# A change to a kernel

A Trainium2 kernel in Tile. Each change is traced through the code before it is run; then its result is given, and at the end why.

## The inputs

From the reference program:

~~~python
D_MODEL = 1024
BATCH = 1
SEQ = 256
DEPTH = 2
GRID_W = 64
CTX_LEN = 256
BRANCH_W = 512
N_BRANCH = 3
ML_HEADS = 4
ML_DH = 128
ML_W = ML_HEADS * ML_DH
ML_CHUNK = 64
ML_CONV = 3
DF_HEADS = 4
DF_DQK = 64
DF_DV = 128
DF_W = DF_HEADS * DF_DV
DF_QBLOCK = 128
ROPE_BASE = 10000.0
NA_HEADS = 8
NA_DH = 64
NA_W = NA_HEADS * NA_DH
NA_KH = 8
NA_KW = 16
NA_KBW = 2 * NA_KW
D_FF = 2816
EPS = 1e-6
IN_SIZES = (ML_W, ML_W, ML_W, ML_W, 4 * ML_HEADS,
            2 * DF_HEADS * DF_DQK, 2 * DF_HEADS * DF_DQK, DF_W,
            NA_W, NA_W, NA_W,
            N_BRANCH * D_MODEL)
D_IN = sum(IN_SIZES)
kernel_name = "hybrid_mlstm_diffattn_natten_macaron_dit"
_drawn_inputs = setup_inputs
def setup_inputs(seed: int = 0) -> dict:
    key = jax.random.key(seed)
    ks = jax.random.split(key, 24)
    D = D_MODEL
    def nrm(k, shape, s):
        return jax.random.normal(k, shape, jnp.float32) * s
    ib = nrm(ks[12], (DEPTH, 2, 1, ML_HEADS), 0.1)
    fb = 3.0 + 3.0 * jax.random.uniform(ks[13], (DEPTH, 2, 1, ML_HEADS), jnp.float32)
    return {
        'x': nrm(ks[0], (BATCH, SEQ, D), 1.0),
        'c': nrm(ks[1], (BATCH, D), 1.0),
        'ctx': nrm(ks[2], (BATCH, CTX_LEN, D), 1.0),
        'c_ctx': nrm(ks[3], (D,), 1.0),
        'w_ada': nrm(ks[4], (DEPTH, D, 9 * D), D ** -0.5),
        'b_ada': nrm(ks[5], (DEPTH, 9 * D), 0.02),
        'norm_g': 1.0 + nrm(ks[6], (DEPTH, 3, D), 0.05),
        'ffn_w1': nrm(ks[7], (DEPTH, 2, D, 2 * D_FF), D ** -0.5),
        'ffn_w2': nrm(ks[8], (DEPTH, 2, D_FF, D), D_FF ** -0.5),
        'w_in': nrm(ks[9], (DEPTH, D, D_IN), D ** -0.5),
        'ml_conv_w': nrm(ks[10], (DEPTH, ML_CONV, 2 * ML_W), ML_CONV ** -0.5),
        'ml_conv_b': nrm(ks[11], (DEPTH, 2 * ML_W), 0.02),
        'ml_gate_b': jnp.concatenate([ib, fb], axis=2).reshape(DEPTH, 4 * ML_HEADS),
        'ml_norm_g': 1.0 + nrm(ks[14], (DEPTH, ML_W), 0.05),
        'df_lambda': nrm(ks[15], (DEPTH, 4, DF_DQK), 0.1),
        'df_norm_g': 1.0 + nrm(ks[16], (DEPTH, DF_W), 0.05),
        'na_rel_bias': nrm(ks[17], (DEPTH, NA_HEADS, 2 * NA_KH - 1, 2 * NA_KW - 1), 0.1),
        'w_branch': nrm(ks[18], (DEPTH, N_BRANCH, BRANCH_W, D), BRANCH_W ** -0.5),
        'w_out': nrm(ks[19], (DEPTH, D, D), D ** -0.5),
        'final_g': 1.0 + nrm(ks[20], (D,), 0.05),
    }
def setup_inputs(seed=0):
    import zlib
    import numpy as np
    out = dict(_drawn_inputs(seed))
    spreads = {}
    factors = {'ml_conv_b': 8.0,
     'ml_norm_g': 4.601,
     'df_lambda': 8.0,
     'df_norm_g': 3.489,
     'na_rel_bias': 8.0}
    for name, (base, spread) in spreads.items():
        noise = np.random.default_rng([zlib.crc32(name.encode()), seed]).standard_normal(out[name].shape)
        drawn = base * np.exp(spread * noise) if base else spread * noise
        out[name] = __import__('jax').numpy.asarray(drawn.astype(out[name].dtype))
    for name, factor in factors.items():
        out[name] = (out[name] * factor).astype(out[name].dtype)
    return out
~~~

## The kernel

This version passes the check below. Parts that the changes do not touch are left out, as marked.

~~~python
import math
from contextlib import ExitStack, nullcontext
import numpy as np
import concourse.bass as bass
import concourse.tile as tile
from concourse import mybir
from concourse._compat import with_exitstack
F32 = mybir.dt.float32
F32R = mybir.dt.float32r
AF = mybir.ActivationFunctionType
ALU = mybir.AluOpType
AX = mybir.AxisListType
P = 128
D = 1024
KC = D // P
L = 2
FF = 2816
NF = FF // P
NCTX = 256
NLAT = 256
T = NCTX + NLAT
NT = T // P
EPS = 1e-6
HML = 4
HDF = 4
HNA = 8
SLICES = (slice(0, NCTX), slice(NCTX, T))
W2CUT = (0, 8, 15, 22)
TILE_G = 52
MASKED = -1.0e30
UB = 3
TB = 18
AHEAD = 400
AHEAD_A = 150
class Beside:
    def __init__(self):
        self.now, self.timed, self.count = [], [], 0
    def add(self, gen, steps, ticks):
        self.now.append([gen, steps / max(ticks, 1), 0.0])
    def at(self, gen, ticks):
        self.timed.append([gen, [self.count + t for t in ticks]])
    def tick(self):
        self.count += 1
        for e in list(self.timed):
            while e[1] and e[1][0] <= self.count:
                e[1].pop(0)
                next(e[0], None)
            if not e[1]:
                self.timed.remove(e)
        for e in list(self.now):
            e[2] += e[1]
            while e[2] >= 1.0:
                e[2] -= 1.0
                if next(e[0], "end") == "end":
                    self.now.remove(e)
                    break
    def drain(self, gen=None):
        for e in self.now + self.timed:
            if gen is None or e[0] is gen:
                for _ in e[0]:
                    pass
                (self.now if e in self.now else self.timed).remove(e)
@with_exitstack
def tile_backbone(ctx: ExitStack, tc: tile.TileContext, I, out: bass.AP):
    nc = tc.nc
    mm = nc.tensor.matmul
    ctx.enter_context(tc.manual_schedule(engines={mybir.EngineType.PE}))
    cp = ctx.enter_context(tc.tile_pool(name="cp", bufs=1))
    wp = ctx.enter_context(tc.tile_pool(name="wp", bufs=3))
    hp = ctx.enter_context(tc.tile_pool(name="hp", bufs=1))
    np_ = ctx.enter_context(tc.tile_pool(name="np", bufs=2))
    ps = ctx.enter_context(tc.tile_pool(name="ps", bufs=8, space=bass.MemoryType.PSUM))
    beside = Beside()
    tick = beside.tick
    def psum():
        return ps.tile([P, 512], F32, tag="p", name="p")
    def const(name, shape, eng=None):
        t = cp.tile(shape, F32, name="c_" + name)
        (eng or nc.scalar).dma_start(out=t, in_=I[name])
        return t
    cT = const("cT", [P, KC, 2])
    b_ada = const("b_ada", [P, L, 9, KC])
    norm_g = const("norm_g", [P, L, 3, KC])
    ident = const("ident", [P, P])
    x = cp.tile([P, KC, T], F32, name="x")
    for dt in range(KC):
        nc.scalar.dma_start(out=x[:, dt, :], in_=I["xT"][:, dt, :])
    ones = cp.tile([P, P], F32, name="ones")
    nc.gpsimd.memset(ones, 1.0)
    half = cp.tile([P, 8], F32, name="half")
    nc.gpsimd.memset(half, -0.5)
    modT = [cp.tile([P, 9, 2, KC], F32, name=f"modT{l}") for l in range(L)]
    amod = [cp.tile([P, 3, 2, KC], F32, name=f"amod{l}") for l in range(L)]
    gmod = [cp.tile([P, 3, 2, KC], F32, name=f"gmod{l}") for l in range(L)]
    sc = cp.tile([P, KC, 32], F32, name="sc")
    nc.gpsimd.memset(sc, 0.0)
    pick = cp.tile([P, 2, 32], F32, name="pick")
    nc.gpsimd.memset(pick, 0.0)
    for t in range(2):
        nc.gpsimd.memset(pick[:, t, t:t + 1], 1.0)
    th = cp.tile([P, KC, 2], F32, name="cth")
    nc.scalar.activation(th, cT, AF.Tanh, scale=0.5)
    nc.vector.scalar_tensor_tensor(th, th, 1.0, cT, ALU.add, ALU.mult)
    nc.vector.tensor_scalar_mul(sc[:, :, 0:2], th, 0.5)
    def ada_rows(l, mod, kc):
        raw = wp.tile([P, 1024], F32, tag="raw", name="raw", bufs=4)
        nc.sync.dma_start(out=raw, in_=I["w_ada"][l, kc * P:(kc + 1) * P, mod * D:(mod + 1) * D])
        return raw
    def ada_first(l, mod):
        pa = psum()
        for kc in range(KC):
            raw = ada_rows(l, mod, kc)
            for j in range(4):
                mm(pa[32 * j:32 * j + 32, 0:256], sc[:, kc, :], raw[:, j * 256:(j + 1) * 256],
                   start=kc == 0, stop=kc == KC - 1)
            yield
        yield from ada_end(l, mod, pa)
    def ada(l, mods, pool):
        for mod in mods:
            acc = [pool.tile([P, 1024], F32, tag=tag, name="acc") for tag in ("whi", "wlo")]
            for kc in range(KC):
                raw = ada_rows(l, mod, kc)
                for t in range(2):
                    if kc == 0:
                        nc.vector.tensor_scalar_mul(acc[t], raw, sc[:, kc, t:t + 1])
                    else:
                        nc.vector.scalar_tensor_tensor(acc[t], raw, sc[:, kc, t:t + 1], acc[t], ALU.mult, ALU.add)
                yield
            yield
            pa = psum()
            for t in range(2):
                for j in range(4):
                    mm(pa[32 * j:32 * j + 32, 0:256], pick[:, t, :], acc[t][:, j * 256:(j + 1) * 256],
                       start=t == 0, stop=t == 1)
            yield from ada_end(l, mod, pa)
    def ada_end(l, mod, pa):
        rows = np_.tile([P, 256], F32, tag="rows", name="rows", bufs=1)
        nc.scalar.copy(rows, pa[:, 0:256])
        yield
        pt = psum()
        for q in range(2):
            nc.tensor.transpose(pt[:, q * P:(q + 1) * P], rows[:, q * P:(q + 1) * P], ident)
        v = pt[:, 0:256].rearrange("p (q j c) -> p j q c", q=2, j=4)
        for cls in range(2):
            nc.vector.tensor_tensor(
                modT[l][:, mod, cls, :].rearrange("p (j q) -> p j q", j=4), v[:, :, :, cls],
                b_ada[:, l, mod, :].rearrange("p (j q) -> p j q", j=4), ALU.add)
        which, what = divmod(mod, 3)
        if what == 1:
            for cls in range(2):
                nc.vector.scalar_tensor_tensor(amod[l][:, which, cls, :], modT[l][:, mod, cls, :], 1.0,
                                               norm_g[:, l, which, :], ALU.add, ALU.mult)
        elif what == 2:
            nc.vector.tensor_scalar_mul(gmod[l][:, which], modT[l][:, mod], 0.5 if which == 1 else 0.25)
    def split(hi, lo, src):
        nc.scalar.copy(hi, src)
        nc.vector.tensor_sub(lo, src, hi.bitcast(F32))
    def weights(src, n=1024, extra=None, soon=False):
        raw = wp.tile([P, 1024], F32, tag="raw", name="raw", bufs=4)
        nc.sync.dma_start(out=raw[:, :n], in_=src)
        hi = (extra or wp).tile([P, 1024], F32R, tag="whi", name="whi")
        lo = (extra or wp).tile([P, 1024], F32R, tag="wlo", name="wlo")
        with tc.high_priority(offset=AHEAD) if soon else nullcontext():
            split(hi[:, :n], lo[:, :n], raw[:, :n])
        return hi, lo
    def three(dst, w, wat, a, aat, start, stop):
        mm(dst, w[0][:, wat], a[1][:, aat[0], aat[1]], start=start, stop=False)
        mm(dst, w[0][:, wat], a[0][:, aat[0], aat[1]], start=False, stop=False)
        mm(dst, w[1][:, wat], a[0][:, aat[0], aat[1]], start=False, stop=stop)
    def dense(pt, w, k0, a, at, first, last, n=KC):
        for k in range(n):
            three(pt[:, at], w, slice(k * P, (k + 1) * P), a, (k0 + k, at), first and k == 0, last and k == n - 1)
            tick()
    def split_pair(name):
        return (hp.tile([P, KC, T], F32R, tag="hhi", name="hhi"),
                hp.tile([P, KC, T], F32R, tag="hlo", name="hlo"))
    ssq = cp.tile([P, T], F32, name="ssq")
    def square_sum(dt, cs):
        if dt == 0:
            nc.scalar.activation(ssq[:, cs], x[:, dt, cs], AF.Square)
            return
        sq = np_.tile([P, 256], F32, tag="sq", name="sq", bufs=2)
        nc.scalar.activation(sq, x[:, dt, cs], AF.Square)
        nc.vector.tensor_tensor(ssq[:, cs], ssq[:, cs], sq, ALU.add)
    def rstd_rows(cs):
        n = (cs.stop - cs.start) // P
        p1 = psum()
        for t in range(n):
            mm(p1[:, t:t + 1], ssq[:, cs.start + t * P:cs.start + (t + 1) * P], ones[:, 0:1], start=True, stop=True)
        r = np_.tile([P, 4], F32, tag="r", name="r")
        dg = np_.tile([P, 2, P], F32, tag="dg", name="dg", bufs=1)
        with tc.high_priority(offset=AHEAD):
            nc.vector.tensor_scalar(r[:, :n], p1[:, :n], 1.0 / D, EPS, ALU.mult, ALU.add)
            nc.gpsimd.tensor_tensor(r[:, :n], r[:, :n], half[:, :n], ALU.pow)
            for t in range(n):
                nc.vector.tensor_scalar_mul(dg[:, t, :], ident, r[:, t:t + 1])
        yield
        p2 = psum()
        for t in range(n):
            mm(p2[:, t * P:(t + 1) * P], ones, dg[:, t, :], start=True, stop=True)
        yield p2
    def norm_mod(l, which, h, cls, scaled=None):
        cs = SLICES[cls]
        rows = rstd_rows(cs)
        yield next(rows)
        rb = next(rows)
        yield
        us = []
        def scale(kc):
            u = scaled[:, kc, cs] if scaled else np_.tile([P, 256], F32, tag="u", name="u", bufs=UB)
            nc.vector.scalar_tensor_tensor(u, x[:, kc, cs], amod[l][:, which, cls, kc:kc + 1], rb[:, 0:256],
                                           ALU.mult, ALU.mult)
            us.append(u)
        if scaled:
            for kc in range(KC):
                scale(kc)
            yield
        for kc in range(KC):
            if not scaled:
                scale(kc)
            shift = modT[l][:, 3 * which, cls, kc:kc + 1]
            nc.scalar.activation(h[0][:, kc, cs], us[kc], AF.Identity, bias=shift)
            nc.vector.scalar_tensor_tensor(h[1][:, kc, cs], us[kc], shift, h[0][:, kc, cs].bitcast(F32),
                                           ALU.add, ALU.subtract)
        yield
    def residual(l, which, dt, pt, cls, nxt):
        cs = SLICES[cls]
        with tc.high_priority(offset=AHEAD) if dt >= KC - 2 else nullcontext():
            nc.vector.scalar_tensor_tensor(x[:, dt, cs], pt[:, cs], gmod[l][:, which, cls, dt:dt + 1],
                                           x[:, dt, cs], ALU.mult, ALU.add)
            if nxt:
                square_sum(dt, cs)
    def norm_begin(l, which, h, before):
        if before is None:
            with tc.tile_pool(name="first", bufs=1) as fp:
                scaled = fp.tile([P, KC, T], F32, name="scaled")
                g, g1 = (norm_mod(l, which, h, c, scaled) for c in (0, 1))
                vec = ada_first(l, 3 * which)
                for f in (g, g1, vec, vec, vec, vec, g, g1, g, g1):
                    next(f)
                for _ in vec:
                    pass
                next(g)
                next(g1)
            return g1
        g, g1 = norm_mod(l, which, h, 0), norm_mod(l, which, h, 1)
        beside.at(g, (5, 12, 12, 12))
        for k in range(3):
            before(k)
        beside.drain(g)
        return g1
    stack = {}
    def open_pool(name):
        e = stack["pool"] = ExitStack()
        return e.enter_context(tc.tile_pool(name=name, bufs=1, reuse_waits="tile"))
    def close_pool():
        stack.pop("pool").close()
    late = {}
    def load_late():
        if late:
            return
        def load(name, shape):
            t = late[name] = cp.tile(shape, F32, name="c_" + name)
            tc.keep_in_program_order(nc.sync.dma_start(out=t, in_=I[name]))
            return t
        nsel0 = load("nsel", [P, 64])
        for name, shape in (("tri", [P, 2, P]), ("cosT", [P, 256]), ("sinT", [P, 256]), ("nmask", [P, 64]),
                            ("final_g", [P, KC])):
            load(name, shape)
        nsel = late["nselr"] = cp.tile([P, 64], F32R, name="nselr")
        nc.vector.tensor_copy(nsel, nsel0)
        nlam = late["nlam"] = cp.tile([P, L], F32, name="nlam")
        lv = wp.tile([P, 1024], F32, tag="raw", name="lv", bufs=4)[:, 0:L * 256].rearrange(
            "p (l v d) -> p l v d", l=L, v=4)
        tc.keep_in_program_order(
            nc.sync.dma_start(out=lv, in_=I["df_lam"].unsqueeze(0).to_broadcast([P, L, 4, 64])))
        nc.vector.tensor_tensor(lv[:, :, 0::2, :], lv[:, :, 0::2, :], lv[:, :, 1::2, :], ALU.mult)
        ls = cp.tile([P, L, 2], F32, name="ls")
        nc.vector.tensor_reduce(out=ls, in_=lv[:, :, 0::2, :], axis=AX.X, op=ALU.add)
        nc.scalar.activation(ls, ls, AF.Exp)
        for l in range(L):
            li = 0.8 - 0.6 * math.exp(-0.3 * l)
            nc.vector.tensor_sub(nlam[:, l:l + 1], ls[:, l, 1:2], ls[:, l, 0:1])
            nc.vector.tensor_scalar_add(nlam[:, l:l + 1], nlam[:, l:l + 1], -li)
    def ada_all(vectors, pool):
        for l, m in vectors:
            yield from ada(l, (m,), pool)
    def ffn(l, i, classes, out_classes_next, before, vectors):
        which = 2 * i
        cs = slice(SLICES[classes[0]].start, SLICES[classes[-1]].stop)
        both = len(classes) == 2
        h = split_pair("h")
        w1 = I["w1"][l, i]
        w2 = I["w2"][l, i]
        gen = None
        if both:
            gen = norm_begin(l, which, h, before)
        else:
            for _ in norm_mod(l, which, h, classes[0]):
                pass
        pool = open_pool(f"ff{l}{i}")
        ghi = pool.tile([P, NF, T], F32R, name="ghi")
        glo = pool.tile([P, NF, T], F32R, name="glo")
        def act(j, pa, pb):
            g = pool.tile([P, T], F32, tag="g", name="g", bufs=1)[:, cs]
            nc.scalar.activation(g, pa[:, cs], AF.Tanh, scale=0.5)
            nc.vector.scalar_tensor_tensor(g, g, 1.0, pa[:, cs], ALU.add, ALU.mult)
            nc.vector.tensor_tensor(g, g, pb[:, cs], ALU.mult)
            split(ghi[:, j, cs], glo[:, j, cs], g)
        def w1_unit(k, **kw):
            return weights(w1[k], **kw)
        if both:
            ws = [w1_unit(k, extra=pool if k == 3 else None, soon=k < 2) for k in range(4)]
            pts = [psum() for _ in range(4)]
            beside.at(gen, (5, 12, 12, 12))
            for cls in (0, 1):
                if cls:
                    beside.drain(gen)
                at = SLICES[cls]
                for k in (0, 2):
                    for kc in range(KC):
                        for n in (k, k + 1):
                            three(pts[n][:, at], ws[n], slice(kc * P, (kc + 1) * P), h, (kc, at), kc == 0, kc == KC - 1)
                            tick()
                    if cls == 1:
                        act(k // 2, pts[k], pts[k + 1])
        load_late()
        beside.add(ada_all(vectors, pool), 10 * len(vectors), 480 if both else 300)
        for j in range(2 if both else 0, NF):
            pts = []
            for k in (2 * j, 2 * j + 1):
                w = w1_unit(k)
                pts.append(psum())
                dense(pts[-1], w, 0, h, cs, True, True)
            act(j, *pts)
        g = (ghi, glo)
        cuts = list(zip(W2CUT, W2CUT[1:]))
        def unit(dt, u, extra=None):
            a, b = cuts[u]
            return weights(w2[dt][:, a * P:b * P], (b - a) * P, extra)
        def run(pt, w, u, at):
            a, b = cuts[u]
            dense(pt, w, a, g, at, a == 0, b == NF, b - a)
        def whole(dt):
            pt = psum()
            for u in range(len(cuts)):
                run(pt, unit(dt, u), u, cs)
            for cls in classes:
                residual(l, which, dt, pt, cls, cls in out_classes_next)
        if not both:
            for dt in range(KC):
                whole(dt)
            beside.drain()
            close_pool()
            return None
        for dt in range(KC - 2):
            whole(dt)
        beside.drain()
        p6, p6t, p7 = psum(), psum(), psum()
        for u in range(2):
            w = unit(6, u)
            run(p6, w, u, SLICES[0])
            run(p6t, w, u, SLICES[1])
        w6 = unit(6, 2, pool)
        c, t = SLICES
        run(p6, w6, 2, c)
        residual(l, which, 6, p6, 0, 0 in out_classes_next)
        w7 = [unit(7, u) for u in range(3)]
        for u in range(3):
            run(p7, w7[u], u, c)
        residual(l, which, 7, p7, 0, 0 in out_classes_next)
        def end(k):
            run(p7, w7[k], k, t)
            if k == 2:
                residual(l, which, 7, p7, 1, 1 in out_classes_next)
                run(p6t, w6, 2, t)
                residual(l, which, 6, p6t, 1, 1 in out_classes_next)
                close_pool()
        return end
    def mixers(l, before):
        full = l < L - 1
        c0 = 0 if full else NCTX
# ... lines 383 to 393 left out
        def small(shape, tag, bufs=2):
            return mp.tile(shape, F32, tag=tag, name=tag, bufs=bufs)
        def t2k(name):
            return mp.tile([P, T], F32, tag="t2k", name=name, bufs=TB)
        def loaded(name, shape, src):
            t = mp.tile(shape, F32, name=name)
            nc.scalar.dma_start(out=t, in_=src)
            return t
# ... lines 402 to 406 left out
        def proj(tile_i, cs):
            w = weights(wf[tile_i])
            pt = psum()
            dense(pt, w, 0, h, cs, True, True)
            return pt
        def v_part(pts, w, u, ts):
            for k2 in range(2):
                kc = 2 * u + k2
                wat = slice(k2 * 512, (k2 + 1) * 512)
                for t in ts:
                    at = slice(t * P, (t + 1) * P)
                    mm(pts[t], h[0][:, kc, at], w[1][:, wat], start=kc == 0, stop=False)
                    mm(pts[t], h[0][:, kc, at], w[0][:, wat], start=False, stop=False)
                    mm(pts[t], h[1][:, kc, at], w[0][:, wat], start=False, stop=kc == KC - 1)
                    tick()
        def proj_v(vi):
            pts = [psum() for _ in range(NT)]
            for u in range(4):
                v_part(pts, weights(wv[vi, u]), u, range(NT))
            return pts
        def v_tile(name, ones_too=False):
            v = mp.tile([P, NT, HML, 132], F32, tag="v", name=name, bufs=2)
            if ones_too:
                nc.gpsimd.memset(v[:, :, :, 128:132], 1.0)
            return v
        def pow_rstd(ss, n):
            nc.vector.tensor_scalar(ss, ss, 1.0 / n, EPS, ALU.mult, ALU.add)
            nc.gpsimd.tensor_tensor(ss, ss, half[:, 0:4], ALU.pow)
        def transposed(tiles):
            pt = psum()
            for k, a in enumerate(tiles):
                nc.tensor.transpose(pt[:, k * P:(k + 1) * P], a, ident)
            return pt
        def later(gen, n):
            for _ in range(n):
                yield
            yield from gen
        def spread(products, aux=None, steps=1, ticks=1):
            if aux:
                beside.add(aux, steps, ticks)
            for f in products:
                f()
            if aux:
                beside.drain(aux)
        ysum = mp.tile([P, KC, T], F32, name="ysum")
        def gate(i, dt, tag="tg"):
            pg = proj(28 + i * KC + dt, qc)
            t = t2k("tg2") if tag == "t2k" else mp.tile([P, T], F32, tag="tg", name="tg", bufs=2)
            nc.scalar.activation(t[:, qc], pg[:, qc], AF.Tanh, scale=0.5)
            return t
        def branch(i, d2, oT, tgs, y=None):
            w = weights(I["wb"][l, i, d2])
            for k2 in range(2):
# ... lines 460 to 470 left out
                if y:
                    split(y[0][:, dt, qc], y[1][:, dt, qc], ysum[:, dt, qc])
        def merge(i, d2, oT, between=None):
            tgs = [gate(i, 2 * d2 + k2) for k2 in range(2)]
            if between:
                between()
            branch(i, d2, oT[0], tgs)
        def out_pair():
            return (mp.tile([P, 4, T], F32R, tag="ohi", name="ohi", bufs=1),
                    mp.tile([P, 4, T], F32R, tag="olo", name="olo", bufs=1))
# ... lines 481 to 497 left out
        for t, pt in enumerate(pv1):
# ... lines 499 to 505 left out
        def rev(a):
            return a.rearrange("p (s t) -> p s t", s=2)[:, :, ::-1]
        def fwd(a):
            return a.rearrange("p (s t) -> p s t", s=2)
# ... lines 510 to 514 left out
        def scan(a, op):
            b = t2k("scan")
            d = 1
            while d < T:
                nc.vector.tensor_copy(b[0:64, 0:d], a[0:64, 0:d])
                nc.vector.tensor_tensor(b[0:64, d:T], a[0:64, d:T], a[0:64, 0:T - d], op)
                a, b = b, (a if d > 1 else t2k("scan2"))
                d *= 2
            return a
# ... lines 524 to 531 left out
        mt2 = mp.tile([P, T], F32R, name="mt2")
# ... lines 533 to 540 left out
        ztT = mp.tile([P, NT, 4, HML], F32, name="ztT")
        em = mp.tile([P, NT, 2, HML], F32, name="em")
        def gates_done():
            pz = transposed([zt[:, t * P:(t + 1) * P] for t in range(NT)])
            nc.vector.tensor_copy(ztT, pz.rearrange("p (t g c) -> p t g c", t=NT, g=4)[:, :, :, 0:HML])
            nc.scalar.activation(em, ztT[:, :, 2:4, :], AF.Exp, scale=-1.0)
# ... lines 547 to 563 left out
        def ml_qk(hd):
            qk[hd] = (conv_silu(proj(hd, qc), hd, qc), conv_silu(proj(4 + hd, allc), 4 + hd, allc))
# ... lines 566 to 570 left out
        hs = {b: mp.tile([P, HML, P], F32, tag="hs", name="hs", bufs=4) for b in qts}
        hss = {b: mp.tile([P, 4], F32, tag="hss", name="hss", bufs=4) for b in qts}
        qscale = 0.25 * 128 ** -0.5
        def in_runs(bs):
            runs = []
            for b in bs:
                if runs and runs[-1][1] == b:
                    runs[-1][1] = b + 1
                else:
                    runs.append([b, b + 1])
            return [slice(b0 * P, b1 * P) for b0, b1 in runs]
# ... lines 582 to 635 left out
        def normed(hs, hss):
            for b in qts:
                pow_rstd(hss[b], P)
                nc.vector.tensor_tensor(hs[b], hs[b], hss[b].unsqueeze(2).to_broadcast([P, HML, P]), ALU.mult)
        def ml_out(oT):
            tos = []
            for hd in range(HML):
                po = proj(8 + hd, qc)
                to = t2k("to")
                nc.scalar.activation(to[:, qc], po[:, qc], AF.Tanh, scale=0.5)
                tos.append(to)
            for hd, to in enumerate(tos):
                pt = transposed([hs[b][:, hd, :] for b in qts])
                v = t2k("ov")[:, qc]
                nc.vector.tensor_scalar_mul(v, pt[:, 0:nq], mg[:, hd:hd + 1])
                nc.vector.scalar_tensor_tensor(v, to[:, qc], 1.0, v, ALU.add, ALU.mult)
                split(oT[0][:, hd, qc], oT[1][:, hd, qc], v)
        def t2r(name):
            return mp.tile([P, T], F32R, tag="t2k", name=name, bufs=TB)
        def halves(pt, cs, key):
            two = [t2r("st") for _ in range(2)]
            rest = t2r("rest") if key else None
            for j, t in enumerate(two):
                own, other = slice(64 * j, 64 * j + 64), slice(64 - 64 * j, 128 - 64 * j)
                nc.scalar.copy(t[own, cs], pt[own, cs])
                if key:
                    nc.scalar.copy(t[other, cs], pt[own, cs])
                nc.vector.tensor_sub((rest[own, cs] if key else t[other, cs]), pt[own, cs], t[own, cs].bitcast(F32))
            return two + [rest] if key else two
        def qk_scores(pS, q, k, j, bb, nk):
            own = slice(64 * j, 64 * j + 64)
            mm(pS[:, 0:nk], q[j][own, bb], k[2][own, 0:nk], start=True, stop=False)
            mm(pS[:, 0:nk], q[j][:, bb], k[j][:, 0:nk], start=False, stop=True)
        def rope(pt):
            lat = SLICES[1]
            t = mp.tile([P, 256], F32, tag="rt", name="rt", bufs=1)
            for g in range(4):
                nc.scalar.copy(t[32 * g:32 * g + 32], pt[32 * (g ^ 1):32 * (g ^ 1) + 32, lat])
            nc.vector.tensor_tensor(t, t, sinT, ALU.mult)
            nc.vector.tensor_tensor(pt[:, lat], pt[:, lat], cosT, ALU.mult)
            nc.vector.tensor_tensor(pt[:, lat], pt[:, lat], t, ALU.add)
        def df_qk(hd):
            got = []
            for ti, cs in ((12 + hd, qc), (16 + hd, allc)):
                pt = proj(ti, cs)
                rope(pt)
                got.append(halves(pt, cs, ti >= 16))
            qk[hd] = got
        ds, dss = {}, {}
        def piped(stages, items):
            state = {}
            for step in range(len(items) + len(stages) - 1):
                for s, f in enumerate(stages):
                    n = step - s
                    if 0 <= n < len(items):
                        with tc.high_priority(offset=AHEAD_A):
                            state[n] = f(items[n], state.get(n))
                        yield
        def df_head(hd):
            q, k = qk.pop(hd)
            def scores(b, _):
                bb = slice(b * P, (b + 1) * P)
                nk = T if b >= 2 else NCTX
                es = []
                mx = small([P, 2], "dmx", 4)
                sm = small([P, 2], "dsm", 4)
                pSs = [psum(), psum()]
                for j in range(2):
                    qk_scores(pSs[j], q, k, j, bb, nk)
                for j, pS in enumerate(pSs):
                    nc.vector.reduce_max(out=mx[:, j:j + 1], in_=pS[:, 0:nk], axis=AX.X)
                    nc.vector.tensor_scalar_mul(mx[:, j:j + 1], mx[:, j:j + 1], -0.125)
                    e = t2k("de")
                    nc.scalar.activation(e[:, 0:nk], pS[:, 0:nk], AF.Exp, bias=mx[:, j:j + 1], scale=0.125,
                                         accum_out=sm[:, j:j + 1])
                    es.append(e)
                nc.vector.reciprocal(sm, sm)
                nc.vector.tensor_tensor(sm[:, 1:2], sm[:, 1:2], nlam[:, l:l + 1], ALU.mult)
                nc.vector.tensor_scalar_mul(es[0][:, 0:nk], es[0][:, 0:nk], sm[:, 0:1])
                nc.vector.scalar_tensor_tensor(es[0][:, 0:nk], es[1][:, 0:nk], sm[:, 1:2], es[0][:, 0:nk],
                                               ALU.mult, ALU.add)
                return es
            def turned(b, es):
                nk = T if b >= 2 else NCTX
                p, pT = es
                pt = transposed([p[:, a * P:(a + 1) * P] for a in range(nk // P)])
                nc.scalar.copy(pT[:, 0:nk], pt[:, 0:nk])
                return pT
            def read(b, pT):
                nk = T if b >= 2 else NCTX
                po = psum()
                for a in range(nk // P):
                    mm(po[:, 0:P], pT[:, a * P:(a + 1) * P], vdv[:, a, hd * P:(hd + 1) * P],
                       start=a == 0, stop=a == nk // P - 1)
                junk = small([P, P], "junk", 1)
                nc.scalar.activation(junk, po[:, 0:P], AF.Square, accum_out=dss[b][:, hd:hd + 1])
                nc.vector.tensor_copy(ds[b][:, hd, :], po[:, 0:P])
            return piped((scores, turned, read), list(qts))
        def df_out(oT):
            for hd in range(HDF):
                pt = transposed([ds[b][:, hd, :] for b in qts])
                nc.scalar.mul(oT[0][:, hd, qc], pt[:, 0:nq], dfg[:, hd:hd + 1])
                nc.vector.scalar_tensor_tensor(oT[1][:, hd, qc], pt[:, 0:nq], dfg[:, hd:hd + 1],
                                               oT[0][:, hd, qc].bitcast(F32), ALU.mult, ALU.subtract)
        relb = I["relb"]
        def na_bias(b, hp2):
# ... lines 742 to 753 left out
        def na_qk(hp2):
            got = []
            for ti, cs in ((20 + hp2, qc), (24 + hp2, allc)):
                got.append(halves(proj(ti, cs), cs, ti >= 24))
            qk[hp2] = got
# ... lines 759 to 782 left out
            def turned(b, es):
                nk = T if b >= 2 else NCTX
                got = []
                for e in es:
                    pt = transposed([e[:, a * P:(a + 1) * P] for a in range(nk // P)])
                    pT = t2k("nT")
                    nc.scalar.copy(pT[:, 0:nk], pt[:, 0:nk])
                    got.append(pT)
                return got
            def read(b, pTs):
                nk = T if b >= 2 else NCTX
                po = psum()
                for j, pT in enumerate(pTs):
                    hd = 2 * hp2 + j
                    for a in range(nk // P):
                        mm(po[:, 64 * j:64 * j + 64], pT[:, a * P:(a + 1) * P], vnv[:, a, hd * 64:(hd + 1) * 64],
                           start=a == 0, stop=a == nk // P - 1)
                two = slice(2 * hp2, 2 * hp2 + 2)
                nc.vector.tensor_tensor(ns[b][:, two, :], po[:, 0:128].rearrange("p (h d) -> p h d", h=2),
                                        nsum[b][:, two].unsqueeze(2).to_broadcast([P, 2, 64]), ALU.mult)
            return piped((scores, turned, read), list(qts))
        def na_out(oT):
            for k in range(4):
                pt = transposed([ns[b][:, 2 * k:2 * k + 2, :].rearrange("p h d -> p (h d)") for b in qts])
                nc.scalar.copy(oT[0][:, k, qc], pt[:, 0:nq])
                nc.vector.tensor_sub(oT[1][:, k, qc], pt[:, 0:nq], oT[0][:, k, qc].bitcast(F32))
        def do(f, *a):
            return lambda: f(*a)
# ... lines 811 to 814 left out
        for t, pt in enumerate(proj_v(1)):
# ... lines 816 to 822 left out
        for b in qts:
            ds[b] = mp.tile([P, HML, P], F32, tag="hs", name="ds", bufs=4)
            dss[b] = mp.tile([P, 4], F32, tag="hss", name="dss", bufs=4)
# ... lines 826 to 829 left out
        def na_v():
            for t, pt in enumerate(proj_v(2)):
                nc.scalar.copy(vnv[:, t, 0:512], pt)
        spread([do(merge, 0, 3, oT), na_v], df_head(3), 3 * nb, 50)
        normed(ds, dss)
# ... lines 835 to 837 left out
        for b in qts:
            ns[b] = mp.tile([P, HNA, 64], F32, tag="hs", name="ns", bufs=4)
# ... lines 840 to 842 left out
        tgs = []
        spread([do(merge, 1, 3, oT)] + [lambda dt=dt: tgs.append(gate(2, dt, "t2k")) for dt in range(6)],
               na_pair(3), 3 * nb, 60)
        tgs.append(gate(2, 6, "t2k"))
        oT = [out_pair()]
        na_out(oT[0])
        tgs.append(gate(2, 7, "t2k"))
        y = split_pair("y")
        for d2 in range(4):
            branch(2, d2, oT[0], tgs[2 * d2:2 * d2 + 2], y)
        beside.drain()
        def out_tile(dt, pt, w, at):
            dense(pt, w, 0, y, at, True, True)
        for dt in range(KC - 3 if full else KC):
            pt = psum()
            out_tile(dt, pt, weights(I["wo"][l, dt]), qc)
            for cls in (0, 1) if full else (1,):
                residual(l, 1, dt, pt, cls, True)
        if not full:
            close_pool()
            return None
        rest = []
        for dt in range(KC - 3, KC):
            rest.append((dt, psum(), weights(I["wo"][l, dt])))
            out_tile(*rest[-1], SLICES[0])
            residual(l, 1, dt, rest[-1][1], 0, True)
        def end(k):
            dt, pt, w = rest[k]
            out_tile(dt, pt, w, SLICES[1])
            residual(l, 1, dt, pt, 1, True)
            if k == 2:
                close_pool()
        return end
    for _ in ada_first(0, 1):
        pass
    for dt in range(KC):
        for cls in (0, 1):
            square_sum(dt, SLICES[cls])
    end = None
    for l in range(L):
        last = l == L - 1
        end = ffn(l, 0, (0, 1), (0, 1), end, [(l, m) for m in ((3, 4, 5, 6, 7, 8) if last else (2, 3, 4, 5, 6, 7))])
        end = mixers(l, end)
        end = ffn(l, 1, (1,) if last else (0, 1), (0, 1), end,
                  [] if last else [(l, 8), (l + 1, 0), (l + 1, 1), (l + 1, 2)])
    rows = rstd_rows(SLICES[1])
    next(rows)
    rb = next(rows)
    for kc in range(KC):
        o = x[:, kc, SLICES[1]]
        nc.vector.scalar_tensor_tensor(o, o, late["final_g"][:, kc:kc + 1], rb[:, 0:256], ALU.mult, ALU.mult)
        (nc.scalar if kc % 2 else nc.sync).dma_start(out=out[kc * P:(kc + 1) * P, :], in_=o)
def _rope():
    t = np.arange(NLAT)
    row = (t // 64).astype(np.float32)
    col = (t % 64).astype(np.float32)
    fr = (np.float32(10000.0) ** (-np.arange(0, 32, 2, dtype=np.float32) / np.float32(32))).astype(np.float32)
    ang = np.concatenate([row[:, None] * fr, col[:, None] * fr], axis=-1).astype(np.float32)
    return np.cos(ang).T.astype(np.float32), np.sin(ang).T.astype(np.float32)
def _constants():
    eye = np.eye(P, dtype=np.float32)
    s = np.arange(P)
    tri = np.zeros((P, 2, P), np.float32)
    tri[:, 0, :] = np.where(s[:, None] <= s[None, :], 0.0, MASKED)
    tri[:, 1, :] = np.where(s[:, None] >= s[None, :], 0.0, MASKED)
    cos, sin = _rope()
    cosT = np.tile(cos, (4, 1))
    sinT = np.concatenate([-sin, sin, -sin, sin], axis=0)
    nsel = np.concatenate([-np.eye(64, dtype=np.float32)] * 2, axis=0)
    c = np.arange(64)
    lo = np.clip(c - 8, 0, 48)
    ok = (c[None, :] >= lo[:, None]) & (c[None, :] < lo[:, None] + 16)
    nmask = np.tile(np.where(ok, 0.0, MASKED).astype(np.float32), (2, 1))
    return dict(ident=eye, nsel=nsel, tri=tri, cosT=cosT, sinT=np.ascontiguousarray(sinT), nmask=nmask)
def _layout(i):
    a = {k: np.asarray(v) for k, v in i.items()}
    o = {}
    def cols(v, *lead):
        return np.ascontiguousarray(np.moveaxis(v.reshape(*v.shape[:-1], -1, P), -1, 0))
    o["xT"] = np.ascontiguousarray(
        np.concatenate([a["ctx"][0], a["x"][0]], 0).T.reshape(KC, P, T).transpose(1, 0, 2))
    o["cT"] = np.ascontiguousarray(np.stack([a["c_ctx"], a["c"][0]], -1).reshape(KC, P, 2).transpose(1, 0, 2))
    o["w_ada"] = np.ascontiguousarray(a["w_ada"])
    o["b_ada"] = cols(a["b_ada"]).reshape(P, L, 9, KC)
    o["norm_g"] = cols(a["norm_g"])
    o["final_g"] = cols(a["final_g"])
    def blocks(w, n):
        lead = w.shape[:-2]
        k = w.shape[-2] // P
        w = w.reshape(*lead, k, P, n, P)
        m = len(lead)
        return np.ascontiguousarray(np.moveaxis(w, (m + 2, m + 1, m, m + 3), (m, m + 1, m + 2, m + 3))).reshape(
            *lead, n, P, k * P)
# ... lines 936 to 946 left out
    at = 2064
# ... lines 948 to 973 left out
def kernel(**inputs):
# ... lines 975 to 978 left out
    for name, a in _layout(inputs).items():
        arrays[f"in_{name}"] = a
        aps[name] = nc.dram_tensor(f"in_{name}", a.shape, mybir.dt.from_np(a.dtype), kind="ExternalInput").ap()
    out = nc.dram_tensor("out_0", (D, NLAT), F32, kind="ExternalOutput").ap()
# ... lines 983 to 987 left out
~~~

## The check

Each version is built for the chip and then run in the instruction-level simulator with its race detector on. The run must end, and the outputs must be finite and agree with the reference within bounds. A version can fail by a data race, a semaphore race, a deadlock, NaN or inf, wrong values, a read of memory that it has not written, or a refusal by the build. The simulator fills memory that was never written with NaN and refuses most reads of bytes that still belong to an earlier tile. Tile gives a tile its slot at its first write; tiles of one tag take their slots in the order in which the code first writes them, while other ready work may be reordered; a deadlock over slots is found when the kernel is built.

## Change 1, to the kernel above

~~~diff
--- before.py
+++ after.py
@@ -31,7 +31,8 @@
 UB = 3
 TB = 18
 AHEAD = 400
-AHEAD_A = 150
+FIRST = 6
+COLD = ((8, 10, 12, 14, 16, 17), (16, 18, 20, 22, 23, 24))
 class Beside:
     def __init__(self):
         self.now, self.timed, self.count = [], [], 0
@@ -60,6 +61,19 @@
                 for _ in e[0]:
                     pass
                 (self.now if e in self.now else self.timed).remove(e)
+class Joined:
+    def __init__(self, pool, n, m):
+        self.pool, self.n, self.m = pool, n, m
+        self.a, self.b = pool.tile([P, m, T], F32R, name="head"), None
+    def before(self, dtype, shape):
+        return self.pool.tile(shape, dtype, tag="tail", name="room", bufs=1)
+    def __getitem__(self, key):
+        p, k, t = key
+        if k < self.m:
+            return self.a[p, k, t]
+        if self.b is None:
+            self.b = self.pool.tile([P, self.n - self.m, T], F32R, tag="tail", name="tail", bufs=1)
+        return self.b[p, k - self.m, t]
 @with_exitstack
 def tile_backbone(ctx: ExitStack, tc: tile.TileContext, I, out: bass.AP):
     nc = tc.nc
@@ -78,13 +92,13 @@
         t = cp.tile(shape, F32, name="c_" + name)
         (eng or nc.scalar).dma_start(out=t, in_=I[name])
         return t
-    cT = const("cT", [P, KC, 2])
-    b_ada = const("b_ada", [P, L, 9, KC])
-    norm_g = const("norm_g", [P, L, 3, KC])
-    ident = const("ident", [P, P])
+    cT = const("cT", [P, KC, 2], nc.sync)
     x = cp.tile([P, KC, T], F32, name="x")
     for dt in range(KC):
-        nc.scalar.dma_start(out=x[:, dt, :], in_=I["xT"][:, dt, :])
+        nc.sync.dma_start(out=x[:, dt, :], in_=I["xT"][:, dt, :])
+    b_ada = const("b_ada", [P, L, 9, KC], nc.gpsimd)
+    norm_g = const("norm_g", [P, L, 3, KC], nc.gpsimd)
+    ident = const("ident", [P, P], nc.gpsimd)
     ones = cp.tile([P, P], F32, name="ones")
     nc.gpsimd.memset(ones, 1.0)
     half = cp.tile([P, 8], F32, name="half")
@@ -106,15 +120,33 @@
         raw = wp.tile([P, 1024], F32, tag="raw", name="raw", bufs=4)
         nc.sync.dma_start(out=raw, in_=I["w_ada"][l, kc * P:(kc + 1) * P, mod * D:(mod + 1) * D])
         return raw
-    def ada_first(l, mod):
+    def ada_first(l, mod, part, room):
         pa = psum()
-        for kc in range(KC):
-            raw = ada_rows(l, mod, kc)
-            for j in range(4):
-                mm(pa[32 * j:32 * j + 32, 0:256], sc[:, kc, :], raw[:, j * 256:(j + 1) * 256],
-                   start=kc == 0, stop=kc == KC - 1)
+        c0 = mod * D + part * 512
+        for k2 in range(KC // 2):
+            raw = room[:, k2, :]
+            nc.sync.dma_start(out=raw.rearrange("p (k c) -> p k c", k=2),
+                              in_=I["w_ada"][l, k2 * 256:(k2 + 1) * 256, c0:c0 + 512].rearrange("(k p) c -> p k c", k=2))
+            for k in range(2):
+                kc = 2 * k2 + k
+                for j in range(4):
+                    mm(pa[32 * j:32 * j + 32, 0:P], sc[:, kc, :], raw[:, k * 512 + j * P:k * 512 + (j + 1) * P],
+                       start=kc == 0, stop=kc == KC - 1)
             yield
-        yield from ada_end(l, mod, pa)
+        rows = np_.tile([P, 256], F32, tag="rows", name="rows", bufs=1)[:, 0:P]
+        with tc.high_priority(offset=AHEAD):
+            nc.scalar.copy(rows, pa[:, 0:P])
+        yield
+        pt = psum()
+        nc.tensor.transpose(pt[:, 0:P], rows, ident)
+        ks = slice(4 * part, 4 * part + 4)
+        v = pt[:, 0:P].rearrange("p (j c) -> p j c", j=4)
+        with tc.high_priority(offset=AHEAD):
+            for cls in range(2):
+                nc.vector.tensor_tensor(modT[l][:, mod, cls, ks], v[:, :, cls], b_ada[:, l, mod, ks], ALU.add)
+                if mod % 3 == 1:
+                    nc.vector.scalar_tensor_tensor(amod[l][:, mod // 3, cls, ks], modT[l][:, mod, cls, ks], 1.0,
+                                                   norm_g[:, l, mod // 3, ks], ALU.add, ALU.mult)
     def ada(l, mods, pool):
         for mod in mods:
             acc = [pool.tile([P, 1024], F32, tag=tag, name="acc") for tag in ("whi", "wlo")]
@@ -155,11 +187,10 @@
     def split(hi, lo, src):
         nc.scalar.copy(hi, src)
         nc.vector.tensor_sub(lo, src, hi.bitcast(F32))
-    def weights(src, n=1024, extra=None, soon=False):
+    def weights(src, n=1024, extra=None, soon=False, room=None):
         raw = wp.tile([P, 1024], F32, tag="raw", name="raw", bufs=4)
         nc.sync.dma_start(out=raw[:, :n], in_=src)
-        hi = (extra or wp).tile([P, 1024], F32R, tag="whi", name="whi")
-        lo = (extra or wp).tile([P, 1024], F32R, tag="wlo", name="wlo")
+        hi, lo = room or ((extra or wp).tile([P, 1024], F32R, tag=tag, name=tag) for tag in ("whi", "wlo"))
         with tc.high_priority(offset=AHEAD) if soon else nullcontext():
             split(hi[:, :n], lo[:, :n], raw[:, :n])
         return hi, lo
@@ -199,29 +230,22 @@
         for t in range(n):
             mm(p2[:, t * P:(t + 1) * P], ones, dg[:, t, :], start=True, stop=True)
         yield p2
-    def norm_mod(l, which, h, cls, scaled=None):
+    def norm_part(l, which, h, kc, cls, rb):
+        cs = SLICES[cls]
+        u = np_.tile([P, 256], F32, tag="u", name="u", bufs=UB)
+        nc.vector.scalar_tensor_tensor(u, x[:, kc, cs], amod[l][:, which, cls, kc:kc + 1], rb, ALU.mult, ALU.mult)
+        shift = modT[l][:, 3 * which, cls, kc:kc + 1]
+        nc.scalar.activation(h[0][:, kc, cs], u, AF.Identity, bias=shift)
+        nc.vector.scalar_tensor_tensor(h[1][:, kc, cs], u, shift, h[0][:, kc, cs].bitcast(F32),
+                                       ALU.add, ALU.subtract)
+    def norm_mod(l, which, h, cls):
         cs = SLICES[cls]
         rows = rstd_rows(cs)
         yield next(rows)
         rb = next(rows)
         yield
-        us = []
-        def scale(kc):
-            u = scaled[:, kc, cs] if scaled else np_.tile([P, 256], F32, tag="u", name="u", bufs=UB)
-            nc.vector.scalar_tensor_tensor(u, x[:, kc, cs], amod[l][:, which, cls, kc:kc + 1], rb[:, 0:256],
-                                           ALU.mult, ALU.mult)
-            us.append(u)
-        if scaled:
-            for kc in range(KC):
-                scale(kc)
-            yield
         for kc in range(KC):
-            if not scaled:
-                scale(kc)
-            shift = modT[l][:, 3 * which, cls, kc:kc + 1]
-            nc.scalar.activation(h[0][:, kc, cs], us[kc], AF.Identity, bias=shift)
-            nc.vector.scalar_tensor_tensor(h[1][:, kc, cs], us[kc], shift, h[0][:, kc, cs].bitcast(F32),
-                                           ALU.add, ALU.subtract)
+            norm_part(l, which, h, kc, cls, rb[:, 0:256])
         yield
     def residual(l, which, dt, pt, cls, nxt):
         cs = SLICES[cls]
@@ -231,18 +255,6 @@
             if nxt:
                 square_sum(dt, cs)
     def norm_begin(l, which, h, before):
-        if before is None:
-            with tc.tile_pool(name="first", bufs=1) as fp:
-                scaled = fp.tile([P, KC, T], F32, name="scaled")
-                g, g1 = (norm_mod(l, which, h, c, scaled) for c in (0, 1))
-                vec = ada_first(l, 3 * which)
-                for f in (g, g1, vec, vec, vec, vec, g, g1, g, g1):
-                    next(f)
-                for _ in vec:
-                    pass
-                next(g)
-                next(g1)
-            return g1
         g, g1 = norm_mod(l, which, h, 0), norm_mod(l, which, h, 1)
         beside.at(g, (5, 12, 12, 12))
         for k in range(3):
@@ -293,14 +305,15 @@
         w1 = I["w1"][l, i]
         w2 = I["w2"][l, i]
         gen = None
-        if both:
+        cold = both and not before
+        if both and before:
             gen = norm_begin(l, which, h, before)
-        else:
+        elif not both:
             for _ in norm_mod(l, which, h, classes[0]):
                 pass
         pool = open_pool(f"ff{l}{i}")
         ghi = pool.tile([P, NF, T], F32R, name="ghi")
-        glo = pool.tile([P, NF, T], F32R, name="glo")
+        glo = Joined(pool, NF, 6) if cold else pool.tile([P, NF, T], F32R, name="glo")
         def act(j, pa, pb):
             g = pool.tile([P, T], F32, tag="g", name="g", bufs=1)[:, cs]
             nc.scalar.activation(g, pa[:, cs], AF.Tanh, scale=0.5)
@@ -309,7 +322,49 @@
             split(ghi[:, j, cs], glo[:, j, cs], g)
         def w1_unit(k, **kw):
             return weights(w1[k], **kw)
-        if both:
+        def cold_start(n):
+            rooms = glo.before(F32, [P, KC, 1024])
+            scale, shift = ([ada_first(l, 3 * which + what, part, rooms[:, 4 * (1 - what):4 * (1 - what) + 4, :])
+                             for part in (0, 1)] for what in (1, 0))
+            for dt in range(KC):
+                for at in SLICES:
+                    square_sum(dt, at)
+            rows = [rstd_rows(at) for at in SLICES]
+            next(scale[0])
+            for r in rows:
+                next(r)
+            rb = pool.tile([P, 2, 256], F32, name="rb")
+            for cls, r in enumerate(rows):
+                next(scale[0])
+                nc.scalar.copy(rb[:, cls], next(r)[:, 0:256])
+            for g in (scale[0], shift[0]):
+                for _ in g:
+                    pass
+            ws = []
+            for k in range(n):
+                at = 6 + 4 * k
+                room = [ghi[:, a:a + 2, :].rearrange("p a t -> p (a t)") for a in (at, at + 2)] if k < 4 else None
+                ws.append(w1_unit(k, room=room, soon=k < 2))
+            pts = [psum() for _ in range(n)]
+            beside.at(scale[1], COLD[0])
+            beside.at(shift[1], COLD[1])
+            for part, order in enumerate(((0, 2, 4), (4, 0, 2))):
+                if part:
+                    beside.drain()
+                for kc in range(4 * part, 4 * part + 4):
+                    for cls in (0, 1):
+                        norm_part(l, which, h, kc, cls, rb[:, cls])
+                for k in order:
+                    for kc in range(4 * part, 4 * part + 4):
+                        for j in (k, k + 1):
+                            three(pts[j], ws[j], slice(kc * P, (kc + 1) * P), h, (kc, slice(0, T)),
+                                  kc == 0, kc == KC - 1)
+                            tick()
+                    if part:
+                        act(k // 2, pts[k], pts[k + 1])
+        if cold:
+            cold_start(FIRST)
+        elif both:
             ws = [w1_unit(k, extra=pool if k == 3 else None, soon=k < 2) for k in range(4)]
             pts = [psum() for _ in range(4)]
             beside.at(gen, (5, 12, 12, 12))
@@ -326,7 +381,7 @@
                         act(k // 2, pts[k], pts[k + 1])
         load_late()
         beside.add(ada_all(vectors, pool), 10 * len(vectors), 480 if both else 300)
-        for j in range(2 if both else 0, NF):
+        for j in range(FIRST // 2 if cold else 2 if both else 0, NF):
             pts = []
             for k in (2 * j, 2 * j + 1):
                 w = w1_unit(k)
@@ -688,7 +743,7 @@
                 for s, f in enumerate(stages):
                     n = step - s
                     if 0 <= n < len(items):
-                        with tc.high_priority(offset=AHEAD_A):
+                        with tc.high_priority(offset=150):
                             state[n] = f(items[n], state.get(n))
                         yield
         def df_head(hd):
@@ -873,11 +928,6 @@
             if k == 2:
                 close_pool()
         return end
-    for _ in ada_first(0, 1):
-        pass
-    for dt in range(KC):
-        for cls in (0, 1):
-            square_sum(dt, SLICES[cls])
     end = None
     for l in range(L):
         last = l == L - 1
~~~

### Trace

1. Hunks in the diff's order.
   - Constants: `AHEAD_A` goes; `FIRST = 6` and `COLD` arrive.
   - `Joined`: a `head` tile [P,6,512], and one tag `tail` (bufs=1) shared by `room` [P,8,1024] F32 and `tail` [P,16,512] F32R.
   - Loads: cT and x move to sync; b_ada, norm_g and ident move to gpsimd.
   - `ada_first` works on half a vector (512 columns), reads its weights from `room`, and writes modT and amod itself.
   - `weights` takes `room`; `norm_mod` loses `scaled` and is split into `norm_part`; the cold branch of `norm_begin` goes.
   - `ffn` gains `cold_start` with `rb` [P,2,256], six PSUM accumulators and weights kept in unused rows of `ghi`. The main loop starts at j=3.
   - `piped` uses the literal 150. The top-level `ada_first` and `square_sum` go.

2. Which calls are cold? `cold = both and not before`. Layer 0's first ffn gets `end = None`. The second ffn of layer 0 gets the `end` of a full mixer, and layer 1's first ffn gets the `end` of a both-class ffn. The last ffn has `both` false. Exactly one call is cold. `glo` is a `Joined` only there, and `glo.before` is called only there.

3. The half-vector load. `c0 = mod * D + part * 512`. For k2=0 the source is rows 0..255, viewed `(k p) c -> p k c`, into a [P,2,512] view of `room[:, 0, :]`. So column `k*512 + c` of partition p holds row `(2*k2+k)*128 + p`, which matches `kc = 2 * k2 + k`. The last read, k=1 and j=3, is 896..1024, inside 1024. The last rows are 768..1023.

4. The matmul writes `pa[32 * j:32 * j + 32, 0:P]` from `sc[:, kc, :]`, which has 32 columns with 2..31 zeroed by memset. The four j fill all 128 partitions, so `rows` copies only written PSUM. Does `start=kc == 0` for j=1 clear the open group of j=0? The Trainium skill's PSUM page makes the cleared region one bank by the quadrants written. Each j has its own quadrant, so the groups stand.

5. The transpose. `pt[col, 32j+cls]` holds the modulation column `part*512 + 128j + col`, that is kc = 4*part + j. `v[:, :, cls]` has shape [P,4], as does `modT[l][:, mod, cls, ks]` with ks = 4*part..4*part+4. The old code placed chunk 2j+q at the same kc index. The vector add has one PSUM input and one SBUF input, which is legal. For mod=1 `mod // 3` is 0, so `amod[:, 0]` is filled. Mod 0 fills the shift. Gate 2 stays in `vectors`.

6. Room reuse. Scale uses rooms 0..3 and shift 4..7, and both parts of one kind use the same four rows. Part 1 of scale begins at tick 8, after part 0 was exhausted by `for g in (scale[0], shift[0])`. The DMA's overwrite waits on the earlier PE reads, which precede it in PE order. No cycle arises.

7. Could `tail` still collide with `room`? `glo[:, j, cs]` with j<6 goes to `a`. The first `b` access is act(6), after every `ada_first` has ended. Both tiles are 8*1024*4 = 16*512*4 = 32768 bytes in one slot, and the later tile waits for the earlier one's release. Reads in `dense` pass an integer `k0 + k` from 0 to 21, so `k - 6` stays within 0..15, all written.

8. The ghi rooms: `at = 6 + 4 * k`. k=0 takes rows 6..9, k=1 10..13, k=2 14..17, k=3 18..21. The last slice, 20:22, ends at NF. A pair of rows is contiguous, 1024 elements, as `weights` needs. Units 4 and 5 use `wp`'s whi/wlo, with three slots each. During the cold phase act writes rows 0..2. The main loop writes rows 3, 4, 5 and then 6; row 6 held ws[0], whose last matmul is earlier on PE, and the overwrite is a tracked dependency.

9. `rstd_rows` runs for both classes before either p2, while `dg` has bufs=1. Does dg1 block dg0's reader? dg1's first write waits for release of dg0, read by p2 of class 0. PE order is: scale k2=0, p1 for both, k2=1, p2 of class 0, k2=2, p2 of class 1. The class 0 p2 needs only dg0 and its bank, so it runs and frees the slot. There is no loop.

10. Cold ticks. `ada_first` has five yields, so six `next` calls finish it, and each COLD tuple has six entries. Part 0 makes 3*4*2 = 24 ticks. Scale ends at tick 17 and shift at tick 24, so modT and amod for kc 4..7 are traced before part 1's `norm_part`. `beside.drain()` would finish anything left. For part 0, scale[0] and shift[0] are exhausted first.

11. PSUM has eight slots. Before `pts`: pa, two p1, two p2, pt, pa, pt, each with readers already traced. At tick 16, pts 0..3, scale's pa and shift's pa are live, six in all. pts4 makes seven and scale's pt eight. pts5 is then first written, needing scale's pa released; its only reader is the `rows` copy traced at tick 16, which depends on earlier PE work. At tick 24 shift's pt needs one slot: scale's pt is freed by vector adds and shift's pa by its copy. PE never waits on later PE work. `rows` (bufs=1) is read by a transpose before the next half's copy.

12. Accumulators: part 0 starts each `pts[j]` at kc=0, part 1 stops at kc=7, each bank separate. Orders (0,2,4) and (4,0,2) both cover all six. act(2), act(0), act(1) then write rows 2, 0, 1. The main loop starts at `FIRST // 2` = 3 with units 6 and 7, so none is missing or doubled.

13. `rb[:, cls]` is written by a scalar copy of p2 before `norm_part` reads it. `norm_part` takes x and rb from SBUF, both starting at partition 0, so the quadrant warning does not apply. `ssq` is written by `square_sum` before p1.

14. Space, in bytes per partition.
   - cp: 64+576+192+512+16384+512+32+1152+384+384+1024+256+64+2048 = 23584; with load_late's tiles, 27520.
   - wp 40960, hp 32768, np 1024+2048+64+1024+3072 = 7232.
   - ff pool: ghi 45056, head 12288, tail 32768, g 2048, rb 2048, whi and wlo 8192, giving 102400.
   - Total 210880 against about 212,800: about 1,900 to spare. Left-out lines might add to cp; those printed fit.

15. Gate timing: steps are 60 over 480 ticks, one per eight. Vector 2 finishes near tick 88, and 19*16 = 304 ticks pass before the first residual. The pool's whi/wlo are now first taken by `ada`, and `w6` takes them after the drain.

16. Moved loads: ident is first read by the dg scaling and by the transposes, b_ada and norm_g by the vector adds; all follow their DMAs as tracked accesses. `AHEAD_A` has no other printed use. The left-out parts (_layout, branch, conv_silu, kernel, mixers, ml_head, na_bias, na_pair, scores) are not judged.

17. Weighing. No printed line gives a fault. The riskiest new access is `tail` over `room`, closed by `if k < self.m` and by all room reads preceding act(6). The thin space margin and the full PSUM pool at ticks 17 and 18 are the remaining risks. The forecast is a pass.

Verdict before the run: it passes the check (chance of passing: 86 in 100).

### Result

The version passed the check.

## Why change 1 passed

A near version deadlocked:

~~~text
DeadlockException: Deadlock detected!
Tile p_440 (needed by I-441, InstMatmult from kernel.py::141) is waiting for a slot of tag 'p' (without tag= or offset=, a tile's tag is its name) of pool 'ps' (bufs=8); all of that tag's slots are held by p_199, p_211, p_302, p_303, p_304, p_305, p_306, p_427.
Tile whi_686 (needed by I-688, InstTensorCopy from kernel.py::188) is waiting for a slot of tag 'whi' (without tag= or offset=, a tile's tag is its name) of pool 'wp' (bufs=3); all of that tag's slots are held by whi_292, whi_298, whi_649.
[cut]
~~~

From that version to this one:

~~~diff
--- before.py
+++ after.py
@@ -334,8 +334,8 @@
             for r in rows:
                 next(r)
-            rb = []
-            for r in rows:
+            rb = pool.tile([P, 2, 256], F32, name="rb")
+            for cls, r in enumerate(rows):
                 next(scale[0])
-                rb.append(next(r)[:, 0:256])
+                nc.scalar.copy(rb[:, cls], next(r)[:, 0:256])
             for g in (scale[0], shift[0]):
                 for _ in g:
@@ -354,5 +354,5 @@
                 for kc in range(4 * part, 4 * part + 4):
                     for cls in (0, 1):
-                        norm_part(l, which, h, kc, cls, rb[cls])
+                        norm_part(l, which, h, kc, cls, rb[:, cls])
                 for k in order:
                     for kc in range(4 * part, 4 * part + 4):
~~~

The tightest place is the PSUM pool `ps`, eight slots of tag `p`, while six accumulators and two interleaved `ada_first` generators share it. At tick 17 `pts[0]` to `pts[4]` and the shift vector's `pa` hold six slots, and scale's `pt` takes a seventh; scale's own `pa` needs only its already traced `rows` copy to be released. `pts[5]` then makes eight.

That fits because `nc.scalar.copy(rb[:, cls], next(r)[:, 0:256])` gives each `p2` its last reader before the accumulators are written. In the near version `rb.append(next(r)[:, 0:256])` kept both `p2` banks until `norm_part` of part 1. Its holders fit that: p_199 and p_211 are likely the two `p2`, p_302 to p_306 five accumulators, p_427 shift's `pa`. The waiting p_440, needed by I-441, an InstMatmult, is then scale's `pt` at `nc.tensor.transpose(pt[:, 0:P], rows, ident)`. Part 1's reads of `p2` need the amod values that come from that `pt`, so the slots never free. The `whi_686` wait is likely a consequence.

The deciding rule, that a slot stays held until its tile's last reader, fits the message and the lines that differ. The near version failed at build, so nothing reached a chip.

The trace in hindsight. Step 11 decided it: it counts the slots around ticks 16 to 24 and says of the earlier tiles "each with readers already traced", which is true of the `p2` banks only because of the copy that step 13 names. It did not say that `rb` in SBUF is what frees those two banks. Step 17 put `tail` over `room` first and the full PSUM pool among the remaining risks; the near version broke at the PSUM pool. Recounted, the 210880 bytes and about 1,900 to spare hold for the printed tiles with the ff pool. The pass settles the doubt in step 14 about space and in step 17 about slots.

To carry over. When a change interleaves more accumulators and side generators in one PSUM pool, count the tiles held at each first write, including earlier tiles whose last reader is traced later, and check whether that reader depends on the tile that must wait.
